# Per-tile hand-off of the residual stream into the RMS norms (residual, squares, column sums), and narrower zeroing of the pooling buffers

A Trainium2 kernel in raw Bass, reviewed for correctness before it was run.

## The reference

~~~python
import jax, jax.numpy as jnp
from jax import lax
import numpy as np
D_MODEL = 1024
BATCH = 1
SEQ = 256
DEPTH = 2
DEC_BATCH = 8
DEC_SEQ = 1
PAST_LEN = 2048
PAGE_SIZE = 128
D_A = D_MODEL // 2
D_B = D_MODEL // 2
CONV_A = 3
CONV_B = 31
D_IN = 3 * D_A + 2 * D_B
POOL_WINDOWS = (2, 4, 8, 16)
N_POOL = len(POOL_WINDOWS)
POOL_GROUP = D_MODEL // N_POOL
POOL_CTX = max(POOL_WINDOWS) - 1
D_FF = 2816
N_EXPERTS = 8
TOP_K = 2
D_FF_EXPERT = 3584
MOE_BLOCK = 128
N_EVEN = (DEPTH + 1) // 2
N_ODD = DEPTH // 2
EPS = 1e-6
kernel_name = "hybrid_conv_pool_moe_adaln_step"
def rmsnorm(x, g):
    xf = x.astype(jnp.float32)
    y = xf * lax.rsqrt(jnp.mean(xf * xf, axis=-1, keepdims=True) + EPS)
    return (y * g.astype(jnp.float32)).astype(x.dtype)
def layernorm(x, g, b):
    xf = x.astype(jnp.float32)
    mu = jnp.mean(xf, axis=-1, keepdims=True)
    var = jnp.mean(jnp.square(xf - mu), axis=-1, keepdims=True)
    y = (xf - mu) * lax.rsqrt(var + EPS)
    return (y * g.astype(jnp.float32) + b.astype(jnp.float32)).astype(x.dtype)
def causal_depthwise_conv(u, buf, w):
    k = w.shape[0]
    upad = jnp.concatenate([buf.astype(u.dtype), u], axis=1)
    y = lax.conv_general_dilated(upad, w[:, None, :].astype(u.dtype), (1,), 'VALID',
                                 dimension_numbers=('NWC', 'WIO', 'NWC'),
                                 feature_group_count=u.shape[-1])
    return y, upad[:, upad.shape[1] - (k - 1):]
def conv_pair_mixer(h, buf_a, buf_b, w_in, w_conv_a, w_conv_b, b_conv_b, ln_g, ln_b, w_out):
    u = h @ w_in
    a_b, a_c, a_x, b_v, b_g = jnp.split(u, [D_A, 2 * D_A, 3 * D_A, 3 * D_A + D_B], axis=-1)
    ya, new_a = causal_depthwise_conv(a_c * a_x, buf_a, w_conv_a)
    ya = a_b * ya
    glu = b_v * jax.nn.sigmoid(b_g)
    yb, new_b = causal_depthwise_conv(glu, buf_b, w_conv_b)
    yb = jax.nn.silu(layernorm(yb + b_conv_b, ln_g, ln_b))
    y = jnp.concatenate([ya, yb], axis=-1) @ w_out
    return y, new_a, new_b
def pool_mixer(h, buf, start_pos, w_pool, scale):
    n, t, d = h.shape
    upad = jnp.concatenate([buf.astype(h.dtype), h], axis=1)
    cs = jnp.cumsum(upad.astype(jnp.float32), axis=1)
    cs = jnp.concatenate([jnp.zeros((n, 1, d), jnp.float32), cs], axis=1)
    pos = start_pos + jnp.arange(t)
    hf = h.astype(jnp.float32)
    off = POOL_CTX + 1
    groups = []
    for gi, win in enumerate(POOL_WINDOWS):
        sl = slice(gi * POOL_GROUP, (gi + 1) * POOL_GROUP)
        s = cs[:, off:off + t, sl] - cs[:, off - win:off - win + t, sl]
        cnt = jnp.minimum(pos + 1, win).astype(jnp.float32)[None, :, None]
        groups.append(s / cnt - hf[..., sl])
    diff = jnp.stack(groups, axis=2).astype(h.dtype)
    y = jnp.einsum('ntgc,gcd->ntgd', diff, w_pool).reshape(n, t, d)
    return y * scale, upad[:, upad.shape[1] - POOL_CTX:]
def swiglu(h, w_gate, w_up, w_down):
    return (jax.nn.silu(h @ w_gate) * (h @ w_up)) @ w_down
def moe_swiglu(h, w_router, b_router, w_gate, w_up, w_down):
    n, t, d = h.shape
    T = n * t
    xt = h.reshape(T, d)
    logits = xt.astype(jnp.float32) @ w_router.astype(jnp.float32) + b_router.astype(jnp.float32)
    probs = jax.nn.softmax(logits, axis=-1)
    top_p, top_e = lax.top_k(probs, TOP_K)
    top_p = top_p / jnp.sum(top_p, axis=-1, keepdims=True)
    flat_e = top_e.reshape(-1).astype(jnp.int32)
    flat_tok = jnp.repeat(jnp.arange(T, dtype=jnp.int32), TOP_K)
    flat_p = top_p.reshape(-1)
    order = jnp.argsort(flat_e, stable=True)
    se = flat_e[order]
    counts = jnp.zeros((N_EXPERTS,), jnp.int32).at[flat_e].add(1)
    padded = (counts + MOE_BLOCK - 1) // MOE_BLOCK * MOE_BLOCK
    pend = jnp.cumsum(padded)
    pstart = pend - padded
    ustart = jnp.cumsum(counts) - counts
    dest = pstart[se] + jnp.arange(T * TOP_K, dtype=jnp.int32) - ustart[se]
    n_blocks = -(-(T * TOP_K) // MOE_BLOCK) + N_EXPERTS
    n_slots = n_blocks * MOE_BLOCK
    slot_tok = jnp.full((n_slots,), T, jnp.int32).at[dest].set(flat_tok[order])
    slot_p = jnp.zeros((n_slots,), jnp.float32).at[dest].set(flat_p[order])
    block_e = jnp.minimum(jnp.searchsorted(pend, jnp.arange(n_blocks) * MOE_BLOCK, side='right'),
                          N_EXPERTS - 1).astype(jnp.int32)
    x_ext = jnp.concatenate([xt, jnp.zeros((1, d), xt.dtype)], axis=0)
    xs = x_ext[slot_tok].reshape(n_blocks, MOE_BLOCK, d)
    def expert_block(args):
        xb, e = args
        return swiglu(xb, w_gate[e], w_up[e], w_down[e])
    ys = lax.map(expert_block, (xs, block_e)).reshape(n_slots, d)
    out = jnp.zeros((T + 1, d), jnp.float32).at[slot_tok].add(ys.astype(jnp.float32) * slot_p[:, None])
    return out[:T].astype(h.dtype).reshape(n, t, d)
def _trunk(x, c, st_a, st_b, st_c, start_pos, p):
    new_a, new_b, new_c = [], [], []
    cs = jax.nn.silu(c)
    for i in range(DEPTH):
        j = i // 2
        mod = (cs @ p['w_ada'][i] + p['b_ada'][i])[:, None, :]
        sh_m, sc_m, g_m, sh_f, sc_f, g_f = jnp.split(mod, 6, axis=-1)
        h = rmsnorm(x, p['norm_mix'][i]) * (1 + sc_m) + sh_m
        if i % 2 == 0:
            y, na, nb = conv_pair_mixer(h, st_a[j], st_b[j], p['w_in'][j], p['w_conv_a'][j],
                                        p['w_conv_b'][j], p['b_conv_b'][j], p['ln_b_g'][j],
                                        p['ln_b_b'][j], p['w_out'][j])
            new_a.append(na)
            new_b.append(nb)
        else:
            y, nc = pool_mixer(h, st_c[j], start_pos, p['w_pool'][j], p['pool_scale'][j])
            new_c.append(nc)
        x = x + g_m * y
        h = rmsnorm(x, p['norm_ffn'][i]) * (1 + sc_f) + sh_f
        if i % 2 == 0:
            f = swiglu(h, p['w_ffn_gate'][j], p['w_ffn_up'][j], p['w_ffn_down'][j])
        else:
            f = moe_swiglu(h, p['w_router'][j], p['b_router'][j], p['w_exp_gate'][j],
                           p['w_exp_up'][j], p['w_exp_down'][j])
        x = x + g_f * f
    y = rmsnorm(x, p['norm_out'])
    return y, jnp.stack(new_a), jnp.stack(new_b), jnp.stack(new_c)
def setup_inputs(seed: int = 0) -> dict:
    key = jax.random.key(seed)
    ks = jax.random.split(key, 32)
    f32 = jnp.float32
    nrm = lambda k, s, sc: jax.random.normal(k, s, f32) * sc
    D = D_MODEL
    return {
        "x_prompt": nrm(ks[0], (BATCH, SEQ, D), 1.0),
        "x_sample": nrm(ks[1], (DEC_BATCH, DEC_SEQ, D), 1.0),
        "state_a": nrm(ks[2], (N_EVEN, DEC_BATCH, CONV_A - 1, D_A), 1.0),
        "state_b": nrm(ks[3], (N_EVEN, DEC_BATCH, CONV_B - 1, D_B), 0.5),
        "state_c": nrm(ks[4], (N_ODD, DEC_BATCH, POOL_CTX, D), 1.0),
        "c_prompt": nrm(ks[5], (BATCH, D), 1.0),
        "c_sample": nrm(ks[6], (DEC_BATCH, D), 1.0),
        "w_ada": nrm(ks[7], (DEPTH, D, 6 * D), 0.5 * D ** -0.5),
        "b_ada": nrm(ks[8], (DEPTH, 6 * D), 0.02),
        "norm_mix": 1.0 + nrm(ks[9], (DEPTH, D), 0.02),
        "norm_ffn": 1.0 + nrm(ks[10], (DEPTH, D), 0.02),
        "norm_out": 1.0 + nrm(ks[11], (D,), 0.02),
        "w_in": nrm(ks[12], (N_EVEN, D, D_IN), D ** -0.5),
        "w_conv_a": nrm(ks[13], (N_EVEN, CONV_A, D_A), CONV_A ** -0.5),
        "w_conv_b": nrm(ks[14], (N_EVEN, CONV_B, D_B), CONV_B ** -0.5),
        "b_conv_b": nrm(ks[15], (N_EVEN, D_B), 0.02),
        "ln_b_g": 1.0 + nrm(ks[16], (N_EVEN, D_B), 0.02),
        "ln_b_b": nrm(ks[17], (N_EVEN, D_B), 0.02),
        "w_out": nrm(ks[18], (N_EVEN, D_A + D_B, D), (D_A + D_B) ** -0.5),
        "w_ffn_gate": nrm(ks[19], (N_EVEN, D, D_FF), D ** -0.5),
        "w_ffn_up": nrm(ks[20], (N_EVEN, D, D_FF), D ** -0.5),
        "w_ffn_down": nrm(ks[21], (N_EVEN, D_FF, D), D_FF ** -0.5),
        "w_pool": nrm(ks[22], (N_ODD, N_POOL, POOL_GROUP, POOL_GROUP), POOL_GROUP ** -0.5),
        "pool_scale": 1.0 + nrm(ks[23], (N_ODD, D), 0.1),
        "w_router": nrm(ks[24], (N_ODD, D, N_EXPERTS), D ** -0.5),
        "b_router": nrm(ks[25], (N_ODD, N_EXPERTS), 0.01),
        "w_exp_gate": nrm(ks[26], (N_ODD, N_EXPERTS, D, D_FF_EXPERT), D ** -0.5),
        "w_exp_up": nrm(ks[27], (N_ODD, N_EXPERTS, D, D_FF_EXPERT), D ** -0.5),
        "w_exp_down": nrm(ks[28], (N_ODD, N_EXPERTS, D_FF_EXPERT, D), D_FF_EXPERT ** -0.5),
    }
def reference(x_prompt, x_sample, state_a, state_b, state_c, c_prompt, c_sample,
              w_ada, b_ada, norm_mix, norm_ffn, norm_out, w_in, w_conv_a, w_conv_b, b_conv_b,
              ln_b_g, ln_b_b, w_out, w_ffn_gate, w_ffn_up, w_ffn_down, w_pool, pool_scale,
              w_router, b_router, w_exp_gate, w_exp_up, w_exp_down):
    p = {
        'w_ada': w_ada, 'b_ada': b_ada, 'norm_mix': norm_mix, 'norm_ffn': norm_ffn,
        'norm_out': norm_out, 'w_in': w_in, 'w_conv_a': w_conv_a, 'w_conv_b': w_conv_b,
        'b_conv_b': b_conv_b, 'ln_b_g': ln_b_g, 'ln_b_b': ln_b_b, 'w_out': w_out,
        'w_ffn_gate': w_ffn_gate, 'w_ffn_up': w_ffn_up, 'w_ffn_down': w_ffn_down,
        'w_pool': w_pool, 'pool_scale': pool_scale, 'w_router': w_router, 'b_router': b_router,
        'w_exp_gate': w_exp_gate, 'w_exp_up': w_exp_up, 'w_exp_down': w_exp_down,
    }
    nb = x_prompt.shape[0]
    dt = x_prompt.dtype
    z_a = jnp.zeros((N_EVEN, nb, CONV_A - 1, D_A), dt)
    z_b = jnp.zeros((N_EVEN, nb, CONV_B - 1, D_B), dt)
    z_c = jnp.zeros((N_ODD, nb, POOL_CTX, D_MODEL), dt)
    y_prompt, pa, pb, pc = _trunk(x_prompt, c_prompt, z_a, z_b, z_c, 0, p)
    y_sample, sa, sb, sc = _trunk(x_sample, c_sample, state_a, state_b, state_c, PAST_LEN, p)
    return (y_prompt, y_sample, pa, sa, pb, sb, pc, sc)
_drawn_inputs = setup_inputs
def setup_inputs(seed=0):
    import zlib
    import numpy as np
    out = dict(_drawn_inputs(seed))
    spreads = {}
    factors = {'norm_out': 22.027,
     'b_conv_b': 8.0,
     'ln_b_g': 24.739,
     'ln_b_b': 27.187,
     'norm_ffn': 5.357,
     'pool_scale': 9.843,
     'b_router': 8.0}
    for name, (base, spread) in spreads.items():
        noise = np.random.default_rng([zlib.crc32(name.encode()), seed]).standard_normal(out[name].shape)
        drawn = base * np.exp(spread * noise) if base else spread * noise
        out[name] = __import__('jax').numpy.asarray(drawn.astype(out[name].dtype))
    for name, factor in factors.items():
        out[name] = (out[name] * factor).astype(out[name].dtype)
    return out
~~~

## The kernel before

This version passed the check below.

Parts that the change does not touch are left out, as marked.

~~~python
from contextlib import ExitStack
import concourse.bass as bass
from concourse import mybir
F32 = mybir.dt.float32
I32 = mybir.dt.int32
ALU = mybir.AluOpType
ACT = mybir.ActivationFunctionType
AX_X = mybir.AxisListType.X
P = 128
D = 1024
DT = D // P
NP = 256
NS = 8
NT = NP + NS
NC = 1 + NS
DA = 512
CT = DA // P
KA, KB = 3, 31
WINDOWS = (2, 4, 8, 16)
CTX = max(WINDOWS) - 1
DFF = 2816
FT = DFF // P
NE = 8
DFE = 3584
EPS = 1e-6
UNIT = 2048
RING = 14
BLK = 512
KH = 2
NARROW, WIDE = 96, 160
PAIRS = DFE // (2 * P)
CHUNKS = DFE // BLK
EXPERT_UNITS = CHUNKS * 2 * KH + PAIRS
TILES = ((0, P), (P, P), (NP, NS))
IN_ORDER = (4, 3, 1, 2, 0)
FFN_STEPS = -(-DFF // BLK)
HALF_BLOCKS = 3 * D // BLK
# ... lines 38 to 69 left out
def bank_uses():
# ... lines 71 to 73 left out
    turn = [0]
    def tiles(labels):
        for label in labels:
            u.append((label, turn[0] % 6))
            turn[0] += 1
    for step in schedule():
        if step[0] == "ada":
            u.append((f"acc{step[1]}_{step[2]}", 7))
        elif step[0] == "in":
            tiles(f"in{step[1]}_{t}" for t in range(4))
        elif step[0] in ("out", "down"):
            tiles(f"{step[0]}{4 * step[1] + t}" for t in range(4))
        elif step[0] in ("gate", "up"):
            tiles(f"{step[0]}{t}" for t in ffn_tiles(step[1]))
        elif step[0] == "mid":
            tiles(["ln_sum", "ln_ssq", "new_a_prompt", "new_a_sample", "new_b_prompt", "new_b_sample"])
        elif step[0] == "norm1":
            tiles(["ssq1"])
        elif step[0] == "state_c":
            tiles(["state_c0", "state_c1"])
    tiles(["ssq2"])
    u += [(f"pool{d}", (d + 1) % 8) for d in range(DT)]
    u += [("new_c_prompt0", 2), ("new_c_prompt1", 3), ("new_c_sample0", 4), ("new_c_sample1", 5), ("ssq3", 6)]
# ... lines 97 to 104 left out
def build(nc, x_prompt, x_sample, state_a, state_b, state_c, c_prompt, c_sample, w_ada, b_ada, norm_mix,
# ... lines 106 to 113 left out
    with ExitStack() as ctx:
        def sb(name, shape, dt=F32):
            return ctx.enter_context(nc.sbuf_tensor(name, shape, dt))
        def sem(name):
            return ctx.enter_context(nc.semaphore(name))
        bank = [ctx.enter_context(nc.psum_tensor(f"bank{b}", [P, 512], F32)) for b in range(8)]
# ... lines 120 to 124 left out
        ROWS = sb("ROWS", [P, 3072])
        HT = sb("HT", [P, DT * NT])
        BIG = sb("BIG", [P, FT * NT])
        MIX = sb("MIX", [P, 4224])
        xT = sb("xT", [P, DT, NT])
        def cut(region, at, *dims):
            n = 1
# ... lines 132 to 139 left out
        x_rows = cut(ROWS, 0, 3, D)
        bada_rows = cut(BIG, 0, P)
        vec_rows = cut(BIG, 128, P)
        conv_b_rows = cut(BIG, 256, P)
        conv_a_rows = cut(BIG, 384, P)
        c_rows = cut(BIG, 512, D)
        state_b_rows = cut(BIG, 1536, 2, DA)
        state_a_rows = cut(BIG, 2560, DA)
        sq = cut(ROWS, 0, DT, NT)
        hT = cut(HT, 0, DT, NT)
        mixed = hT
        a_b = cut(BIG, 0, CT, NT)
        a_c = cut(BIG, CT * NT, CT, NT)
        a_x = cut(BIG, 2 * CT * NT, CT, NT)
        prod_b = cut(BIG, 3 * CT * NT, CT, NS, KB)
        gate_b = cut(BIG, 4 * CT * NT, CT, NT)
        tmp_a = cut(BIG, 5 * CT * NT, CT, NS, KA)
        up_a = cut(MIX, 0, CT, KA - 1 + NP)
        up_b = cut(MIX, 1032, CT, KB - 1 + NP)
# ... lines 159 to 161 left out
        new_rows = ROWS[0:KB - 1, 0:4 * DA].rearrange("p (s n) -> p s n", s=4)
        hid0 = cut(BIG, 0, FT, NT)
        sumA = cut(BIG, 0, DT, 16 + NP)
        sumB = cut(BIG, DT * (16 + NP), DT, 16 + NP)
        state_c_rows = cut(MIX, 0, D)
        st_c = cut(MIX, 1024, DT, NS, CTX)
# ... lines 168 to 176 left out
        slot_row = cut(MIX, 3808, WIDE)
        posb = cut(BIG, 0, NE, NT)
        wgtb = cut(BIG, NE * NT, NE, NT)
        place = cut(BIG, 2 * NE * NT, NT)
        place_b = cut(BIG, 2 * NE * NT + NT, NT)
        sil = [cut(BIG, 2 * NE * NT + 2 * NT + b * 2 * WIDE, 2 * WIDE) for b in range(2)]
        beats = cut(BIG, 5392, 3, NE, NE)
        ties = cut(BIG, 5392 + 192, 3, NE, NE)
        y_rows = h_rows
        ident = sb("ident", [P, P])
# ... lines 187 to 212 left out
        ms = sb("ms", [P, NT])
        tmp8 = sb("tmp8", [P, DT, NS])
        st_a = sb("st_a", [P, CT, NS, KA])
        router = sb("router", [P, DT, NE])
# ... lines 217 to 279 left out
        def _(pool):
# ... lines 281 to 312 left out
            def sample_mod(n):
                pool.wait_ge(on("rstd_ready"), n + 1)
                pool.wait_ge(on("gain_ready"), n + 1)
                hs = hT[:, :, NP:NT]
                link(g.tensor_tensor(hs, xT[:, :, NP:NT], gain[:, n, :, 1:NC], ALU.mult))
                link(g.tensor_tensor(hs, hs, rstd[:, NP:NT].unsqueeze(1).to_broadcast([P, DT, NS]), ALU.mult))
                g.tensor_tensor(hs, hs, shift_of(n)[:, :, 1:NC], ALU.add).then_inc(on("hs_ready"), 1)
# ... lines 320 to 323 left out
            link(g.tensor_tensor(st_a[:, :, :, KA - 1], a_c[:, :, NP:NT], a_x[:, :, NP:NT], ALU.mult))
            pool.sem_inc(on("up_a_ready"), 1)
            for k in range(KA):
                tap = v_conv_a[:, :, k:k + 1].to_broadcast([P, CT, NP])
# ... lines 328 to 345 left out
        def _(act):
# ... lines 347 to 356 left out
            def empty(label, ins):
                ins.then_inc(emptied[plan[label][0]], 1)
            def landed(label):
                act.wait_ge(emptied[plan[label][0]], plan[label][1])
            act.dma_start(c_rows[0:1, :], c_prompt).then_inc(on("c_loaded"), 16)
# ... lines 362 to 367 left out
                      norm_out.rearrange("(t p) -> t p", p=P), b_conv_b[0].rearrange("(t p) -> t p", p=P),
                      ln_b_g[0].rearrange("(t p) -> t p", p=P), ln_b_b[0].rearrange("(t p) -> t p", p=P),
                      pool_scale[0].rearrange("(t p) -> t p", p=P)):
                n = v.shape[0]
                act.dma_start(vec_rows[at:at + n, :], v).then_inc(on("vec_loaded"), 16)
                at += n
            act.dma_start(conv_b_rows[0:KB * CT, :], w_conv_b[0].rearrange("k (t p) -> (k t) p", p=P)).then_inc(on("vec_loaded"), 16)
            act.dma_start(conv_a_rows[0:KA * CT, :], w_conv_a[0].rearrange("k (t p) -> (k t) p", p=P)).then_inc(on("vec_loaded"), 16)
            act.dma_start(state_b_rows[0:120, :, :], state_b[0].rearrange("b k d -> (b k) d").rearrange("(s p) d -> p s d", p=120)).then_inc(on("states_loaded"), 16)
            act.dma_start(state_a_rows[0:2 * NS, :], state_a[0].rearrange("b k d -> (b k) d")).then_inc(on("states_loaded"), 16)
            act.dma_start(router[:], w_router[0].rearrange("(k p) e -> p k e", p=P)).then_inc(on("router_loaded"), 16)
            act.dma_start(b_rt[:], b_router.to_broadcast([P, NE])).then_inc(on("router_loaded"), 16)
            act.dma_start(new_a_sample[0, :, 0:1, :], state_a[0, :, 1:2, :]).then_inc(on("stored"), 16)
            act.dma_start(new_b_sample[0, :, 0:KB - 2, :], state_b[0, :, 1:KB - 1, :]).then_inc(on("stored"), 16)
            act.dma_start(new_c_sample[0, :, 0:CTX - 1, :], state_c[0, :, 1:CTX, :]).then_inc(on("stored"), 16)
            act.wait_ge(on("consts_ready"), 1)
            empty("cond", a.activation(csT[:, :, 0:NC], wait_bank("cond")[:, 0:DT * NC].rearrange("p (t c) -> p t c", c=NC),
                                       ACT.Silu))
            for d in range(1, DT, 2):
                empty(f"x{d}", a.activation(xT[:, d, :], wait_bank(f"x{d}")[:, 0:NT], ACT.Copy))
            landed(f"x{DT - 1}")
            act.sem_inc(on("x_odd"), 1)
            def squares(n):
                act.wait_ge(on("x_ready"), n + 1)
                a.activation(sq.rearrange("p t n -> p (t n)"), xT[:].rearrange("p t n -> p (t n)"),
                             ACT.Square).then_inc(on("sq_ready"), 1)
                act.wait_ge(on("recip_ready"), n + 1)
                a.activation(rstd[:], ms[:], ACT.Sqrt).then_inc(on("rstd_ready"), 1)
            def shifts(n):
                for d in range(DT):
                    act.wait_ge(on("scaled"), n * DT + d + 1)
                    a.activation(hT[:, d, 0:NP], hT[:, d, 0:NP], ACT.Identity,
                                 bias=shift_of(n)[:, d, 0:1]).then_inc(on("h_ready"), 1)
            squares(0)
            for j in range(2):
                src = wait_bank(f"state_b{j}")[:, 0:480].rearrange("p (t b k) -> p t b k", t=2, b=NS)
                for t in range(2):
                    ins = a.activation(st_b[:, 2 * j + t, :, 0:KB - 1], src[:, t], ACT.Copy)
                empty(f"state_b{j}", ins)
            for t in range(CT):
                src = wait_bank("state_a")[:, 0:64].rearrange("p (t b k) -> p t b k", t=CT, b=NS)
                ins = a.activation(st_a[:, t, :, 0:KA - 1], src[:, t], ACT.Copy)
            empty("state_a", ins)
            landed("state_a")
            act.sem_inc(on("state_a_ready"), 1)
            def ada_copy(layer, blk):
                if layer or blk:
                    act.wait_ge(on("ada_turned"), layer * 2 * HALF_BLOCKS + blk)
                label = f"acc{layer}_{blk}"
# ... lines 417 to 421 left out
            for step in schedule()[HALF_BLOCKS:]:
# ... lines 423 to 426 left out
                elif step[1] == 4:
                    for t in range(CT):
                        empty(f"in4_{t}", a.activation(gate_b[:, t, :], wait_bank(f"in4_{t}")[:, 0:NT], ACT.Sigmoid))
                        landed(f"in4_{t}")
                    act.sem_inc(on("gate_b_ready"), 1)
                elif step[1] in in_dst:
                    for t in range(CT):
                        label = f"in{step[1]}_{t}"
                        empty(label, a.activation(in_dst[step[1]][:, t, :], wait_bank(label)[:, 0:NT], ACT.Copy))
                        landed(label)
                        act.sem_inc(on("a_copied"), 1)
            act.wait_ge(on("centred"), CT)
            a.activation(gate_b, yb, ACT.Square).then_inc(on("ln_sq_ready"), 1)
            act.wait_ge(on("ln_recip_ready"), 1)
            a.activation(rstd[:], ms[:], ACT.Sqrt).then_inc(on("ln_rstd_ready"), 1)
# ... lines 442 to 479 left out
            for t in range(3):
                n = TILES[t][1]
                label = f"rows{t}0"
                empty(label, a.activation(h_rows[0:n, t, 0:512], wait_bank(label)[0:n, :], ACT.Copy))
            landed("rows20")
            act.sem_inc(on("rows_even"), 1)
            act.wait_ge(on("centred_logits"), 1)
            a.activation(pr[:], lg[:], ACT.Exp).then_inc(on("exp_ready"), 1)
# ... lines 488 to 528 left out
        @block.vector
        def _(dve):
            v = nc.vector
            chain = [0]
            def link(ins):
                chain[0] += 1
                ins.then_inc(on("dve_chain"), 1)
                dve.wait_ge(on("dve_chain"), chain[0])
            def wait_bank(label):
                b, n = plan[label]
                dve.wait_ge(filled[b], n)
                return bank[b]
            def empty(label, ins):
                ins.then_inc(emptied[plan[label][0]], 1)
            def landed(label):
                dve.wait_ge(emptied[plan[label][0]], plan[label][1])
            dve.sem_inc(on("x_updated"), DT)
            empty("params", v.tensor_copy(vec[:], wait_bank("params")[:, 0:292]))
            landed("params")
            for d in range(0, DT, 2):
                empty(f"x{d}", v.tensor_copy(xT[:, d, :], wait_bank(f"x{d}")[:, 0:NT]))
            landed("x6")
            dve.wait_ge(on("x_odd"), 1)
            dve.sem_inc(on("x_ready"), 1)
            def make_gain(n, norm):
                v.scalar_tensor_tensor(gain[:, n], scale_of(n), 1.0, norm.unsqueeze(2).to_broadcast([P, DT, NC]),
                                       ALU.add, ALU.mult).then_inc(on("gain_ready"), 1)
                dve.wait_ge(on("gain_ready"), n + 1)
            def add_ada(layer, half):
                n = 2 * layer + half + 1
                t0 = half * 3 * DT
                dve.wait_ge(on("ada_turned"), n * HALF_BLOCKS)
                src = bank[6][:, 0:3 * DT * NC].rearrange("p (t c) -> p t c", c=NC)
                v.tensor_tensor(mod[:, layer, t0:t0 + 3 * DT, :], src,
                                bada[:, layer, t0:t0 + 3 * DT].unsqueeze(2).to_broadcast([P, 3 * DT, NC]),
                                ALU.add).then_inc(on("ada_taken"), 1)
                dve.wait_ge(on("ada_taken"), n)
            def mean_square(n):
                label = f"ssq{n}"
                if n < 4:
                    src = wait_bank(label)
                else:
                    dve.wait_ge(on("ssq_final"), 1)
                    src = bank[0]
                ins = v.tensor_scalar(ms[:], src[:, 0:NT], 1.0 / D, EPS, ALU.mult, ALU.add)
                if n < 4:
                    empty(label, ins)
                    landed(label)
                else:
                    link(ins)
                v.reciprocal(ms[:], ms[:]).then_inc(on("recip_ready"), 1)
                dve.wait_ge(on("rstd_ready"), n + 1)
            def scaled(n):
                for d in range(DT):
                    v.scalar_tensor_tensor(hT[:, d, 0:NP], xT[:, d, 0:NP], gain[:, n, d, 0:1], rstd[:, 0:NP],
                                           ALU.mult, ALU.mult).then_inc(on("scaled"), 1)
            def residual(d, src, g):
                v.scalar_tensor_tensor(xT[:, d, 0:NP], src[:, 0:NP], g[:, d, 0:1], xT[:, d, 0:NP], ALU.mult, ALU.add)
                return v.tensor_tensor(tmp8[:, d, :], src[:, NP:NT], g[:, d, 1:NC], ALU.mult)
            def add_samples():
                return v.tensor_tensor(xT[:, :, NP:NT], xT[:, :, NP:NT], tmp8[:], ALU.add)
            def block_residual(name, g):
                for d in range(DT):
                    label = f"{name}{d}"
                    empty(label, residual(d, wait_bank(label), g))
                landed(f"{name}{DT - 1}")
                add_samples().then_inc(on("x_ready"), 1)
            mean_square(0)
            add_ada(0, 0)
            make_gain(0, v_mix[:, 0])
            scaled(0)
            dve.wait_ge(on("pads_ready"), 1)
            dve.wait_ge(on("gate_b_ready"), 1)
            for t in range(CT):
                label = f"in3_{t}"
                src = wait_bank(label)
                v.tensor_tensor(up_b[:, t, KB - 1:], src[:, 0:NP], gate_b[:, t, 0:NP], ALU.mult)
                empty(label, v.tensor_tensor(st_b[:, t, :, KB - 1], src[:, NP:NT], gate_b[:, t, NP:NT], ALU.mult))
                landed(label)
            dve.sem_inc(on("up_b_ready"), 1)
            taps = 0
            for k in range(KB):
                for t in range(CT):
                    src = up_b[:, t, k:k + NP]
                    if k:
                        dve.wait_ge(on("tap_done"), taps - CT + 1)
                        ins = v.scalar_tensor_tensor(yb[:, t, 0:NP], src, v_conv_b[:, t, k:k + 1], yb[:, t, 0:NP],
                                                     ALU.mult, ALU.add)
                    else:
                        ins = v.tensor_scalar(yb[:, t, 0:NP], src, v_conv_b[:, t, 0:1], v_bconv[:, t:t + 1],
# ... lines 619 to 634 left out
            empty("ln_sum", ins)
            landed("ln_sum")
            dve.sem_inc(on("centred"), 1)
            empty("ln_ssq", v.tensor_scalar(ms[:], wait_bank("ln_ssq")[:, 0:NT], 1.0 / DA, EPS, ALU.mult, ALU.add))
            landed("ln_ssq")
            v.reciprocal(ms[:], ms[:]).then_inc(on("ln_recip_ready"), 1)
            dve.wait_ge(on("ln_rstd_ready"), 1)
            for t in range(CT):
                v.tensor_tensor(yb[:, t, :], yb[:, t, :], rstd[:], ALU.mult).then_inc(on("ln_scaled"), 1)
            block_residual("out", gate_of(0))
            mean_square(1)
            scaled(1)
            for i in range(FFN_STEPS):
                for t in ffn_tiles(i):
                    label = f"up{t}"
                    src = wait_bank(label)
                    gb, gn = plan[f"gate{t}"]
                    dve.wait_ge(emptied[gb], gn)
                    empty(label, v.tensor_tensor(hid0[:, t, :], src[:, 0:NT], hid0[:, t, :], ALU.mult))
                if 2 * (i + 1) == HALF_BLOCKS:
                    add_ada(1, 0)
                    make_gain(2, v_mix[:, 1])
                    link(v.tensor_tensor(gate_s[:], gate_of(2), v_scale.unsqueeze(2).to_broadcast([P, DT, NC]), ALU.mult))
            add_ada(1, 1)
            make_gain(3, v_ffn[:, 1])
            block_residual("down", gate_of(1))
            mean_square(2)
            link(v.memset(BIG[:, 0:2 * DT * (16 + NP)], 0.0))
            scaled(2)
            v.reciprocal(share[:], count[:])
            dve.wait_ge(on("h_ready"), 3 * DT)
            dve.wait_ge(on("hs_ready"), 3)
            v.tensor_copy(sumA[:, :, 16:17], hT[:, :, 0:1])
            link(v.tensor_tensor(sumA[:, :, 17:], hT[:, :, 1:NP], hT[:, :, 0:NP - 1], ALU.add))
            bufs = (sumA, sumB)
            for i, w in enumerate(WINDOWS[:-1]):
                src, dst = bufs[i % 2], bufs[(i + 1) % 2]
                d0 = 2 * (i + 1)
                link(v.tensor_tensor(dst[:, d0:, 16:], src[:, d0:, 16:], src[:, d0:, 16 - w:16 - w + NP], ALU.add))
            for i, w in enumerate(WINDOWS):
                src = bufs[i % 2][:, 2 * i:2 * i + 2, 16:]
                h = hT[:, 2 * i:2 * i + 2, :]
                out = diff[:, 2 * i:2 * i + 2, :]
                if w > 1:
                    v.tensor_tensor(out[:, :, 0:w - 1], src[:, :, 0:w - 1],
                                    share[:, 0:w - 1].unsqueeze(1).to_broadcast([P, 2, w - 1]), ALU.mult)
                v.scalar_tensor_tensor(out[:, :, w - 1:NP], src[:, :, w - 1:], 1.0 / w, h[:, :, w - 1:NP],
                                       ALU.mult, ALU.subtract)
                st = st_c[:, 2 * i:2 * i + 2, :, CTX - (w - 1):].rearrange("p t b k -> p (t b) k")
                link(v.tensor_reduce(tmp8[:, 2 * i:2 * i + 2, :].rearrange("p t b -> p (t b)"), st, AX_X, ALU.add))
                link(v.tensor_tensor(tmp8[:, 2 * i:2 * i + 2, :], tmp8[:, 2 * i:2 * i + 2, :], h[:, :, NP:NT], ALU.add))
                v.tensor_tensor(out[:, :, 0:w - 1], out[:, :, 0:w - 1], h[:, :, 0:w - 1], ALU.subtract)
                v.scalar_tensor_tensor(out[:, :, NP:NT], tmp8[:, 2 * i:2 * i + 2, :], 1.0 / w, h[:, :, NP:NT],
                                       ALU.mult, ALU.subtract).then_inc(on("diff_ready"), 1)
            dve.wait_ge(on("diff_ready"), 4)
# ... lines 690 to 696 left out
            empty("logits", v.tensor_tensor(lg[0:NS, 2, :], src[0:NS, 2 * NE:3 * NE], b_rt[0:NS, :], ALU.add))
            landed("logits")
            wide3 = stat[:].unsqueeze(2).to_broadcast([P, 3, NE])
            link(v.tensor_reduce(stat[:], lg[:], AX_X, ALU.max))
# ... lines 701 to 718 left out
            link(v.scalar_tensor_tensor(mask[:], mask[:], 2.0, valid[:], ALU.is_lt, ALU.mult))
            dve.sem_inc(on("mask_ready"), 1)
            link(v.tensor_tensor(pr[:], pr[:], mask[:], ALU.mult))
            link(v.tensor_reduce(stat[:], pr[:], AX_X, ALU.add))
# ... lines 723 to 728 left out
            empty("positions", v.tensor_copy(cnt[:], src[:, 3 * NE:4 * NE]))
            landed("positions")
            v.tensor_scalar(pm[:, :, 0:NE], pm[:, :, 0:NE], -1.0, None, ALU.add).then_inc(on("pm_ready"), 1)
            v.tensor_scalar(flag_f[:, 0:NE], cnt[:], float(NARROW), None, ALU.is_gt)
            v.tensor_scalar(flag_f[:, NE:2 * NE], cnt[:], float(WIDE + NARROW), None, ALU.is_gt)
            link(v.tensor_reduce(stat[:, 0:1], cnt[:], AX_X, ALU.max))
            link(v.tensor_scalar(flag_f[:, 2 * NE + 1:2 * NE + 2], stat[:, 0:1], float(WIDE), 1.0, ALU.is_gt, ALU.add))
            v.tensor_copy(flag[:], flag_f[:]).then_inc(on("flags_ready"), 1)
            dve.wait_ge(on("pm_ready"), 1)
            v.tensor_copy(pos_tab[:, :, 0:NE], pm[:, :, 0:NE])
            link(v.tensor_scalar(pos_tab[:, :, NE:2 * NE], pm[:, :, 0:NE], -float(WIDE), None, ALU.add))
            def pick_matrix(q):
                for t in range(3):
                    n = TILES[t][1]
                    ins = v.tensor_scalar(pick[0:n, t, :], slot_row[0:n, :], pos_tab[0:n, t, bass.ds(q, 1)], None,
                                          ALU.is_equal)
                ins.then_inc(on("pick_ready"), 1)
# ... lines 746 to 752 left out
            empty("turned", v.tensor_copy(pmT[:], wait_bank("turned")[0:2 * NE, 0:NT]))
            landed("turned")
            dve.sem_inc(on("pmT_ready"), 1)
            for kind, dst in (("pos", posb), ("wgt", wgtb)):
                for e in range(NE):
                    label = f"{kind}{e}"
                    empty(label, v.tensor_copy(dst[:, e, :], wait_bank(label)[:, 0:NT]))
            landed(f"wgt{NE - 1}")
            dve.wait_ge(on("flags_ready"), 1)
            passes = dve.value_load(flag[0:1, 2 * NE + 1:2 * NE + 2], min_val=1, max_val=2)
# ... lines 763 to 773 left out
            with dve.Fori(0, passes) as ps:
                with dve.Fori(0, NE) as e:
                    q = ps * NE + e
                    for dst, half in ((place, 0), (place_b, 1)):
                        m = P if half == 0 else WIDE - P
                        v.scalar_tensor_tensor(dst[0:m, :], posb[0:m, bass.ds(e, 1), :].rearrange("p o n -> p (o n)"),
                                               slot_col[0:m, bass.ds(ps, 1), half:half + 1].rearrange("p a b -> p (a b)"),
                                               wgtb[0:m, bass.ds(e, 1), :].rearrange("p o n -> p (o n)"),
                                               ALU.is_equal, ALU.mult).then_inc(on("place_ready"), 1)
                    pick_matrix(q + 1)
                    wide = dve.value_load(flag[0:1, bass.ds(q, 1)], min_val=0, max_val=1)
                    with dve.If(wide == 1):
                        expert_vector(q, WIDE)
                    with dve.Else():
                        expert_vector(q, NARROW)
                    wide_next = dve.value_load(flag[0:1, bass.ds(q + 1, 1)], min_val=0, max_val=1)
                    with dve.If(wide_next == 1):
                        take_batch(q + 1, WIDE)
                    with dve.Else():
                        take_batch(q + 1, NARROW)
                    for d in range(DT):
                        dve.wait_ge(on("scattered"), q * DT + (d + 1))
                        residual(d, bank[(7, 4, 5, 6)[d % 4]], gate_of(3)).then_inc(on("x_updated"), 1)
                    dve.wait_ge(on("x_updated"), q * DT + 2 * DT)
                    add_samples().then_inc(on("samples_added"), 1)
                    dve.wait_ge(on("samples_added"), q + 1)
            dve.sem_inc(on("x_ready"), 1)
            mean_square(4)
            for d in range(DT):
                v.scalar_tensor_tensor(hT[:, d, :], xT[:, d, :], v_out[:, d:d + 1], rstd[:], ALU.mult,
                                       ALU.mult).then_inc(on("y_ready"), 1)
            for t in range(3):
                n = TILES[t][1]
                dve.wait_ge(on("y_turned"), 2 * t + 2)
                v.tensor_copy(y_rows[0:n, t, 512:1024], bank[2 * t + 1][0:n, :]).then_inc(on("y_copied_v"), 1)
        @block.tensor
        def _(pe):
            t_ = nc.tensor
            next_unit = [0]
            def claim(label):
                b, n = plan[label]
                if n > 1:
                    pe.wait_ge(emptied[b], n - 1)
                return bank[b]
            def fill(label, ins):
                ins.then_inc(filled[plan[label][0]], 1)
            def unit():
                n = next_unit[0]
                next_unit[0] += 1
                pe.wait_ge(ring_loaded[n % RING], 16 * (n // RING + 1))
# ... lines 824 to 837 left out
            b = claim("params")
            turn(b[:, 0:96], bada_rows[0:96, :], 96)
            turn(b[:, 96:156], vec_rows[0:60, :], 60)
            turn(b[:, 156:280], conv_b_rows[0:KB * CT, :], KB * CT)
            fill("params", turn(b[:, 280:292], conv_a_rows[0:KA * CT, :], KA * CT))
            pe.wait_ge(on("x_loaded"), 2 * 16)
            for d in range(DT):
                b = claim(f"x{d}")
                for t, (c0, n) in enumerate(TILES):
                    ins = turn(b[:, c0:c0 + n], x_rows[0:n, t, d * P:(d + 1) * P], n)
                fill(f"x{d}", ins)
            pe.wait_ge(on("states_loaded"), 2 * 16)
            for j in range(2):
                b = claim(f"state_b{j}")
                for t in range(2):
                    for h in range(2):
                        ins = turn(b[:, t * 240 + h * 120:t * 240 + (h + 1) * 120],
                                   state_b_rows[0:120, h, (2 * j + t) * P:(2 * j + t + 1) * P], 120)
                fill(f"state_b{j}", ins)
            b = claim("state_a")
            for t in range(CT):
                ins = turn(b[:, t * 16:(t + 1) * 16], state_a_rows[0:16, t * P:(t + 1) * P], 16)
            fill("state_a", ins)
            def column_sums(label, src, tiles):
                b = claim(label)
                for d in range(tiles):
                    ins = t_.matmul(b[:, 0:NT], ones[:], src[:, d, :], start=(d == 0), stop=(d == tiles - 1))
                fill(label, ins)
            def norm(n):
                pe.wait_ge(on("sq_ready"), n + 1)
                column_sums(f"ssq{n}", sq, DT)
            waiting = []
            def ada_turn():
                layer, blk = waiting.pop()
                bk, n = plan[f"acc{layer}_{blk}"]
                pe.wait_ge(emptied[bk], n)
                half = blk // HALF_BLOCKS
                if blk % HALF_BLOCKS == 0:
                    if layer or half:
                        pe.wait_ge(on("ada_taken"), 2 * layer + half)
                    else:
                        pe.wait_ge(emptied[6], plan["x4"][1])
                for f in range(4):
                    c = ((blk % HALF_BLOCKS) * 4 + f) * NC
                    ins = t_.matmul(bank[6][:, c:c + NC], ada_part[:, f * P:(f + 1) * P], pick_sum[:],
                                    start=(blk % HALF_BLOCKS == 0 and f == 0), stop=True, skip_group_check=True)
                ins.then_inc(on("ada_turned"), 1)
            def ada(layer, blk):
                if waiting:
                    ada_turn()
                label = f"acc{layer}_{blk}"
                b = claim(label)
                for h in range(KH):
                    w = unit()
# ... lines 892 to 898 left out
                if (blk + 1) % HALF_BLOCKS == 0:
                    ada_turn()
            def gemm(labels, src, k_tiles, ready=None):
                banks = [None] * len(labels)
                for k0 in range(0, k_tiles, 4):
                    if ready:
                        ready(k0)
                    w = unit()
                    kn = min(4, k_tiles - k0)
# ... lines 908 to 917 left out
            def h_ready(n):
                def ready(k0):
                    if k0 == 0:
                        pe.wait_ge(on("hs_ready"), n + 1)
                    pe.wait_ge(on("h_ready"), n * DT + k0 + 4)
                return ready
            norm(0)
            act_ready = plan["cond"]
# ... lines 926 to 935 left out
            def mid():
                pe.wait_ge(on("conv_b_done"), 1)
                column_sums("ln_sum", yb, CT)
                pe.wait_ge(on("ln_sq_ready"), 1)
                column_sums("ln_ssq", gate_b, CT)
                pe.wait_ge(on("up_a_ready"), 1)
                pe.wait_ge(on("up_b_ready"), 1)
# ... lines 943 to 949 left out
            for step in schedule():
# ... lines 951 to 953 left out
                elif kind == "in":
                    gemm([f"in{step[1]}_{t}" for t in range(4)], hT, DT, h_ready(0) if step[1] == IN_ORDER[0] else None)
                elif kind == "mid":
                    mid()
                elif kind == "out":
                    gemm([f"out{4 * step[1] + f}" for f in range(4)], mixed, DT, None if step[1] else mixed_ready)
                elif kind == "norm1":
                    norm(1)
                elif kind in ("gate", "up"):
                    gemm([f"{kind}{t}" for t in ffn_tiles(step[1])], hT, DT,
                         h_ready(1) if (kind, step[1]) == ("gate", 0) else None)
                elif kind == "state_c":
                    pe.wait_ge(on("state_c_loaded"), 16)
# ... lines 967 to 972 left out
                elif kind == "down":
                    gemm([f"down{4 * step[1] + f}" for f in range(4)], hid0, FT, None if step[1] else hid0_ready)
            pe.wait_ge(on("ada_taken"), 4)
            norm(2)
# ... lines 977 to 1126 left out
                    b = bank[(7, 4, 5, 6)[d % 4]]
                    ins = t_.matmul(b[:, 0:NT], out_rows[0:m, d * P:(d + 1) * P], place[0:m, :], start=True, stop=(w <= P))
                    if w > P:
                        ins = t_.matmul(b[:, 0:NT], out_rows_b[0:w - P, d * P:(d + 1) * P], place_b[0:w - P, :],
                                        start=False, stop=True)
                    ins.then_inc(on("scattered"), 1)
            with pe.Fori(0, passes) as ps:
                with pe.Fori(0, NE) as e:
                    q = ps * NE + e
                    wide = pe.value_load(flag[0:1, bass.ds(q, 1)], min_val=0, max_val=1)
                    with pe.If(wide == 1):
                        expert_tensor(q, WIDE)
                    with pe.Else():
                        expert_tensor(q, NARROW)
                    wide_next = pe.value_load(flag[0:1, bass.ds(q + 1, 1)], min_val=0, max_val=1)
                    with pe.If(wide_next == 1):
                        gather(q + 1, WIDE)
                    with pe.Else():
                        gather(q + 1, NARROW)
                    with pe.If(wide == 1):
                        combine(q, WIDE)
                    with pe.Else():
                        combine(q, NARROW)
            pe.wait_ge(on("sq_ready"), 5)
            for d in range(DT):
                ins = t_.matmul(bank[0][:, 0:NT], ones[:], sq[:, d, :], start=(d == 0), stop=(d == DT - 1))
            ins.then_inc(on("ssq_final"), 1)
            pe.wait_ge(on("y_ready"), DT)
            for t, (c0, n) in enumerate(TILES):
                for h in range(2):
                    for k in range(4):
                        ins = t_.transpose(bank[2 * t + h][0:n, k * P:(k + 1) * P], hT[:, 4 * h + k, c0:c0 + n], ident[:])
                    ins.then_inc(on("y_turned"), 1)
_INS = ['x_prompt', 'x_sample', 'state_a', 'state_b', 'state_c', 'c_prompt', 'c_sample', 'w_ada', 'b_ada', 'norm_mix',
        'norm_ffn', 'norm_out', 'w_in', 'w_conv_a', 'w_conv_b', 'b_conv_b', 'ln_b_g', 'ln_b_b', 'w_out', 'w_ffn_gate',
        'w_ffn_up', 'w_ffn_down', 'w_pool', 'pool_scale', 'w_router', 'b_router', 'w_exp_gate', 'w_exp_up',
        'w_exp_down']
_OUTS = [(1, 256, 1024), (8, 1, 1024), (1, 1, 2, 512), (1, 8, 2, 512), (1, 1, 30, 512), (1, 8, 30, 512),
         (1, 1, 15, 1024), (1, 8, 15, 1024)]
def kernel(**inputs):
    import numpy as _np
    import concourse.bacc as _bacc
    from concourse import mybir as _mybir
    from concourse.bass_utils import run_bass_kernel_spmd as _run
    nc = _bacc.Bacc("TRN2", target_bir_lowering=False, num_devices=1)
    arrays, args = {}, []
    for name in _INS:
        a = _np.ascontiguousarray(inputs[name])
        arrays[f"in_{name}_dram"] = a
        args.append(nc.dram_tensor(f"in_{name}_dram", a.shape, _mybir.dt.from_np(a.dtype), kind="ExternalInput").ap())
    for i, shape in enumerate(_OUTS):
        args.append(nc.dram_tensor(f"out_{i}_dram", shape, _mybir.dt.float32, kind="ExternalOutput").ap())
# ... lines 1179 to 1182 left out
~~~

## The change

The norm that follows each block should no longer wait for the whole residual update. Each of the eight feature tiles is signalled through `x_ready` once its prompt and sample columns are final, ScalarE squares that tile, and TensorE adds it to the column sum, so the three engines overlap. The counts of `x_ready` and `sq_ready` go from one per norm to `DT` per norm. The clearing of the pooling work buffers is cut to the 16 padding columns that the shifted adds read.

~~~diff
--- before.py
+++ after.py
@@ -387,11 +387,11 @@
                 empty(f"x{d}", a.activation(xT[:, d, :], wait_bank(f"x{d}")[:, 0:NT], ACT.Copy))
             landed(f"x{DT - 1}")
             act.sem_inc(on("x_odd"), 1)
             def squares(n):
-                act.wait_ge(on("x_ready"), n + 1)
-                a.activation(sq.rearrange("p t n -> p (t n)"), xT[:].rearrange("p t n -> p (t n)"),
-                             ACT.Square).then_inc(on("sq_ready"), 1)
+                for d in range(DT):
+                    act.wait_ge(on("x_ready"), n * DT + d + 1)
+                    a.activation(sq[:, d, :], xT[:, d, :], ACT.Square).then_inc(on("sq_ready"), 1)
                 act.wait_ge(on("recip_ready"), n + 1)
                 a.activation(rstd[:], ms[:], ACT.Sqrt).then_inc(on("rstd_ready"), 1)
             def shifts(n):
                 for d in range(DT):
@@ -548,9 +548,9 @@
             for d in range(0, DT, 2):
                 empty(f"x{d}", v.tensor_copy(xT[:, d, :], wait_bank(f"x{d}")[:, 0:NT]))
             landed("x6")
             dve.wait_ge(on("x_odd"), 1)
-            dve.sem_inc(on("x_ready"), 1)
+            dve.sem_inc(on("x_ready"), DT)
             def make_gain(n, norm):
                 v.scalar_tensor_tensor(gain[:, n], scale_of(n), 1.0, norm.unsqueeze(2).to_broadcast([P, DT, NC]),
                                        ALU.add, ALU.mult).then_inc(on("gain_ready"), 1)
                 dve.wait_ge(on("gain_ready"), n + 1)
@@ -590,10 +590,10 @@
             def block_residual(name, g):
                 for d in range(DT):
                     label = f"{name}{d}"
                     empty(label, residual(d, wait_bank(label), g))
-                landed(f"{name}{DT - 1}")
-                add_samples().then_inc(on("x_ready"), 1)
+                    landed(label)
+                    v.tensor_tensor(xT[:, d, NP:NT], xT[:, d, NP:NT], tmp8[:, d, :], ALU.add).then_inc(on("x_ready"), 1)
             mean_square(0)
             add_ada(0, 0)
             make_gain(0, v_mix[:, 0])
             scaled(0)
@@ -658,9 +658,10 @@
             add_ada(1, 1)
             make_gain(3, v_ffn[:, 1])
             block_residual("down", gate_of(1))
             mean_square(2)
-            link(v.memset(BIG[:, 0:2 * DT * (16 + NP)], 0.0))
+            v.memset(sumA[:, :, 0:16], 0.0)
+            link(v.memset(sumB[:, :, 0:16], 0.0))
             scaled(2)
             v.reciprocal(share[:], count[:])
             dve.wait_ge(on("h_ready"), 3 * DT)
             dve.wait_ge(on("hs_ready"), 3)
@@ -796,9 +797,9 @@
                         residual(d, bank[(7, 4, 5, 6)[d % 4]], gate_of(3)).then_inc(on("x_updated"), 1)
                     dve.wait_ge(on("x_updated"), q * DT + 2 * DT)
                     add_samples().then_inc(on("samples_added"), 1)
                     dve.wait_ge(on("samples_added"), q + 1)
-            dve.sem_inc(on("x_ready"), 1)
+            dve.sem_inc(on("x_ready"), DT)
             mean_square(4)
             for d in range(DT):
                 v.scalar_tensor_tensor(hT[:, d, :], xT[:, d, :], v_out[:, d:d + 1], rstd[:], ALU.mult,
                                        ALU.mult).then_inc(on("y_ready"), 1)
@@ -857,16 +858,17 @@
             b = claim("state_a")
             for t in range(CT):
                 ins = turn(b[:, t * 16:(t + 1) * 16], state_a_rows[0:16, t * P:(t + 1) * P], 16)
             fill("state_a", ins)
-            def column_sums(label, src, tiles):
+            def column_sums(label, src, tiles, ready=None):
                 b = claim(label)
                 for d in range(tiles):
+                    if ready:
+                        ready(d)
                     ins = t_.matmul(b[:, 0:NT], ones[:], src[:, d, :], start=(d == 0), stop=(d == tiles - 1))
                 fill(label, ins)
             def norm(n):
-                pe.wait_ge(on("sq_ready"), n + 1)
-                column_sums(f"ssq{n}", sq, DT)
+                column_sums(f"ssq{n}", sq, DT, lambda d: pe.wait_ge(on("sq_ready"), n * DT + d + 1))
             waiting = []
             def ada_turn():
                 layer, blk = waiting.pop()
                 bk, n = plan[f"acc{layer}_{blk}"]
@@ -1146,10 +1148,10 @@
                     with pe.If(wide == 1):
                         combine(q, WIDE)
                     with pe.Else():
                         combine(q, NARROW)
-            pe.wait_ge(on("sq_ready"), 5)
             for d in range(DT):
+                pe.wait_ge(on("sq_ready"), 4 * DT + d + 1)
                 ins = t_.matmul(bank[0][:, 0:NT], ones[:], sq[:, d, :], start=(d == 0), stop=(d == DT - 1))
             ins.then_inc(on("ssq_final"), 1)
             pe.wait_ge(on("y_ready"), DT)
             for t, (c0, n) in enumerate(TILES):
~~~

## The check

The check is the build for the chip, then a run in the instruction-level simulator with its race detector on. The run must end, and the outputs must be finite and agree with the reference within bounds. The ways it can end:

A. it passes
B. a data race: two accesses to the same memory (SBUF, PSUM or DRAM) that nothing orders, a PSUM bank conflict among them
C. a semaphore race: a wait that different increments can meet, or an increment or clear that is not ordered with a wait and can change what the wait sees
D. deadlock or hang: instructions wait on each other for ever, whether the build finds the cycle, the simulator stops, or the run times out
E. NaN or inf turns up in an output or on the way
F. wrong values: finite, but they differ from the reference by more than the check allows
G. a read of memory that was never written or still holds another tile's data, or an access out of bounds
H. the build refuses the kernel: no space, an operand or instruction that the hardware rules do not allow, or a check of the builder such as low-precision accumulation
I. the chip stops the program with an error

## The review, before the run

**`x_ready` counts.** `DT` is 8.
- The initial load adds 8 with `dve.sem_inc(on("x_ready"), DT)`.
- The "out" and "down" residuals add one per tile, giving 16 and 24. The pool residual is not among the visible lines. Its banks are planned as `pool{d}`, so it should go through `block_residual` and reach 32.
- The final `sem_inc` reaches 40.
- `squares(n)` waits for `n * DT + d + 1`: 1..8, 9..16, 17..24, 25..32, 33..40. Each range is met only by its own block, and DVE raises the count in order.
- A bulk increment by `DT` already exists for `x_updated`.

**`sq_ready` counts.** ScalarE raises it 8 times per norm. `norm(n)` waits for `n * DT + d + 1` and the final sum for `4 * DT + d + 1`. The first final wait is 33. It needs `x_ready` 33, which exists only after the expert loop and its `samples_added` wait, so `bank[0]` is not touched earlier than before.

**xT and tmp8.** `residual(d)` writes `xT[:, d, 0:NP]`, then `tmp8[:, d, :]` with the `emptied` increment. `landed(label)` waits for that before the sample add reads `tmp8[:, d, :]`. The add carries the `x_ready` increment, so both column ranges are final when ScalarE reads `xT[:, d, :]`. The next tile writes disjoint columns. Later reads by `scaled` and `sample_mod` follow `rstd_ready`, which depends on all eight squares. `add_samples` is still defined for the expert loop.

**Extra `landed` waits.** Each awaits DVE's own increment on that bank. TensorE cannot refill the bank before it, so no other increment can meet the wait and there is no cycle.

**PSUM.** `column_sums` now claims its bank before the `sq_ready` waits. The first matmul needs the claim and one tile, both of which the old order also required, so no new deadlock appears. The claim waits until the previous user has emptied the bank. For `ssq3` that is `pool5` in bank 6. TensorE interleaves no other group there, and start and stop remain at d = 0 and d = 7.

**sq in ROWS.** ScalarE has waited for `recip_ready` of the previous norm, which follows TensorE's last read of the old squares. For n = 0, all x transposes are evacuated before the bulk increment, so `x_rows` is dead. `new_rows` overlaps `sq`. Its DMA reads cannot have been ordered by the old `x_ready`, because DVE waits for no store between the layer norm and the "out" residual. A ScalarE-side wait must order them, and this change leaves that part alone.

**Zeroing.** Old coverage was 2·8·272 = 4352 columns.
- `sumA` columns 16..271 are written completely by the copy (16) and the add (17..271).
- The shifted adds read from columns 14, 12 and 8, so the 16 zeroed columns are enough.
- `sumB[:, 2:, 16:]`, `sumA[:, 4:, 16:]` and `sumB[:, 6:, 16:]` are written before their reads. The unwritten `sumB[:, 0:2, 16:]` is never read.
- The link on the second memset also covers the first, since DVE is in order.
- `hid0` shares these bytes, but the down products are finished by then. `posb` and `wgtb` are fully rewritten, so they need no zeros.

**Shapes and numerics.** `sq[:, d, :]` and `xT[:, d, :]` are both [128, 264] fp32. The squares and the summation order are unchanged.

**Least trust.** `squares(3)` can now write `sq[:, 0, :]` after `pool0` while TensorE still reads `diff` for `pool1`. This is a race only if `diff` lies in ROWS and ScalarE does not handle the `new_c` banks first. MIX has room after `st_c`: 1984 + 2112 = 4096 of 4224. If the `new_c` copies precede `squares(3)` on ScalarE, they also place it after every pool matmul. The definition of `diff` is not visible, so a little doubt stays.

Chances: A 0.82, B 0.09, C 0.02, D 0.03, E 0.005, F 0.015, G 0.01, H 0.005, I 0.005.

Forecast: A

## The result

The version passed the check.

## Which parts matter

Each of these was run through the same check:

- the change without its part at lines 391 to 393 (from `act.wait_ge(on("x_ready"), n + 1)`) of the kernel before: deadlocked ("DeadlockException: Deadlock detected! / simulate(): machine quiescent with 44 timeline(s) still parked — deadlock: /   core 0 I-1515: parked on SemWait { wait: SyncWait { sync_type: semaphore, id: 105, ant_name: Some("bank5_filled"), wait_mode: sem_ge_imm, wait_value: Some(2), wait_reg: None }, receive_overhead_ns: 7 }")
- the change without its part at lines 594 to 662 (from `landed(f"{name}{DT - 1}")`) of the kernel before: deadlocked ("DeadlockException: Deadlock detected! / simulate(): machine quiescent with 55 timeline(s) still parked — deadlock: /   core 0 I-1117: parked on SemWait { wait: SyncWait { sync_type: semaphore, id: 151, ant_name: Some("x_ready"), wait_mode: sem_ge_imm, wait_value: Some(10), wait_reg: None }, receive_overhead_ns: 8 }")
- the change without its part at lines 867 to 1152 (from `pe.wait_ge(on("sq_ready"), n + 1)`) of the kernel before: failed with a data race ("RaceCondition: Single-core race (core 0) / READ(ROWS) without proper synchronization with prior op WRITE(ROWS) which is Activation instruction #28, but this READ is only synchronized with Activation instructions through #27. / Prior Instruction I-942 : ACT Activation wait:S[x_ready]>=2 out=[dt.float32@ROWS_set+264:[[3072, 128], [1, 264]]] in=[dt.float32@xT_set+264:[[2112, 128], [1, 264]], 0, 1, 0] func=ActivationFunctionType.Square  update:S[sq_ready]++1")

## Why

**The counts agree on all three engines.** `DT` is 8.
- DVE gives `x_ready` 8 at the start with `dve.sem_inc(on("x_ready"), DT)`, one per tile in `block_residual`, and 8 at the end.
- ScalarE waits for `n * DT + d + 1` in `squares(n)` and raises `sq_ready` once per tile.
- TensorE waits for the same `n * DT + d + 1` in `norm`, and for `4 * DT + d + 1` in the final sum.

Three runs with one part left out show that these pieces need each other.

**Without the new `squares`.** ScalarE raises `sq_ready` once, then waits for `recip_ready`. By the counts, TensorE passes `sq_ready` 1 in `norm(0)` and stops at 2. DVE, in `mean_square(0)`, needs the filled `ssq0` bank before it can give `recip_ready`. The run deadlocked. The printed waiter is on `bank5_filled`; its label is not printed, so that it is `ssq0` is only consistent.

**Without the part from `landed(f"{name}{DT - 1}")`.** `x_ready` stands at 8, and the "out" block adds only 1.
- The printed waiter wants 10, and `1 * 8 + 1 + 1` = 10, so it is `squares(1)` at `d` = 1.
- DVE's next increment comes in `block_residual("down", ...)`. In DVE's code this follows `mean_square(1)`, which needs TensorE's `ssq1`.
- TensorE waits for the square that ScalarE has not made. The cycle is closed.

**Without the per-tile waits on TensorE.** `sq_ready >= 1` now means one tile, while the sum reads eight. The detector reported a read of `ROWS` against the write at `ROWS_set+264`, whose own wait is `x_ready` >= 2. That is `squares(0)`, `d` = 1.

**`xT` and `tmp8`.** `residual` writes the prompt columns, then `tmp8[:, d, :]`. `landed(label)` waits for that second instruction before the sample add reads it. The add carries the `x_ready` increment, so both column ranges are final when the tile is squared. Leaving the single `landed` after the loop would let the add read `tmp8` with no wait in between (not run).

**The other reader of the sample columns.** These columns are now rewritten tile by tile from the first output tile on. GpSimd's `sample_mod` reads them. For the "out" and "down" blocks TensorE waits for `hs_ready` at the first GEMM on `hT`, and the output tiles come later, so that read is over. Before the pooling, DVE itself waits for `hs_ready` 3.

**Reuse of `sq`.** `squares(n)` ends in program order after the wait for `recip_ready`. That follows DVE's read of the bank filled by the last matmul over the old squares.

**Zeroing.** Columns 16 to 271 of `sumA` are written by the copy and the add. The shifted adds start reading at 14, 12 and 8. Clearing only 0 to 7 would leave old `hid0` values in 8 to 15, finite but wrong (not run). `link` waits on the second memset, and the first precedes it on the same engine.

**Not settled.**
- The second run left out the memset change too, but stopped long before it, so narrower zeroing was never tested alone.
- The two `sem_inc` changes were not isolated.
- What orders `new_rows` and `diff` against the earlier squares lies in lines left out. The full run shows only that the detector found no fault there.

## On a chip

Nothing shown ran on a chip. The page "ScalarE: Activation LUTs" says that `Sqrt` is a table fit with a loose error budget and advises measuring it, so the accuracy of `rstd` on hardware stays open. Whether eight small squares beat one large one is also open, since the page "VectorE: DVE Perf Modes" says SBUF-source ScalarE operations pay a fixed cost per instruction.

## The review in hindsight

The forecast was right. What decided it was the count table: "`squares(n)` waits for `n * DT + d + 1`: 1..8, 9..16, 17..24, 25..32, 33..40. Each range is met only by its own block". The printed values agree with it: 10 in the second run is `squares(1)` at `d` = 1, and 2 in the race report is `squares(0)` at `d` = 1.

The step on `tmp8` was also worked from the code: `landed(label)` stands between the write and the sample add. The zeroing was checked column by column, down to the lowest read at 8.

The doubt kept about `diff` and `squares(3)` was reasonable from the visible code: tile 0 is now signalled through `x_ready` seven pool tiles earlier than before. The passing run closes it for the detector, without showing which line does so. The review placed `sample_mod`'s later read behind `rstd_ready`, but it did not mention the read by the previous norm's `sample_mod`, which the earlier per-tile add also had to respect; the `hs_ready` waits cover it.

## What to carry to other kernels

When a semaphore goes from one increment per phase to one per tile, change the producer, every waiter and any bulk increment together, and write out the value for each phase. A producer left at the old count deadlocked here; a waiter left at the old count could pass after one tile, and the detector reported a race with the write of the next. When a hand-off moves earlier, look again at every buffer the consumer overwrites and every other engine that reads what the producer now changes sooner.
